# A change to a kernel

A Trainium2 kernel in Tile for eight cores. Each change is traced through the code before it is run; then its result is given, and at the end why.

## The inputs

From the reference program:

~~~python
D_MODEL = 1024
BATCH = 1
SEQ = 512
DEPTH = 1
CHUNK = 64
EPS = 1e-6
HG_HEADS = 8
HG_DK = 128
HG_DV = D_MODEL // HG_HEADS
HG_WIDTH_K = HG_HEADS * HG_DK
HG_WIDTH_V = HG_HEADS * HG_DV
GDN_QK_HEADS = 8
GDN_V_HEADS = 16
GDN_DK = 128
GDN_DV = 128
GDN_WIDTH_K = GDN_QK_HEADS * GDN_DK
GDN_WIDTH_V = GDN_V_HEADS * GDN_DV
CONV_K = 4
D_FF = 2816
IN_SIZES = (HG_WIDTH_K, HG_WIDTH_K, HG_WIDTH_V, HG_WIDTH_V,
            GDN_WIDTH_K, GDN_WIDTH_K, GDN_WIDTH_V, GDN_V_HEADS, GDN_V_HEADS, GDN_WIDTH_V,
            D_MODEL, D_MODEL)
IN_WIDTH = sum(IN_SIZES)
kernel_name = "hgrn2_gdn_gated_macaron_block"
_drawn_inputs = setup_float32
def setup_float32(seed: int = 0) -> dict:
    key = jax.random.key(0)
    ks = jax.random.split(key, 20)
    f32 = jnp.float32
    L = DEPTH
    def dense(k, shape):
        return jax.random.normal(k, shape, f32) * shape[-2] ** -0.5
    def gain(k, shape):
        return 1.0 + 0.05 * jax.random.normal(k, shape, f32)
    A = jax.random.uniform(ks[8], (L, GDN_V_HEADS), f32, 1.0, 16.0)
    dt = jnp.exp(jax.random.uniform(ks[9], (L, GDN_V_HEADS), f32, math.log(1e-3), math.log(1e-1)))
    dt_bias = dt + jnp.log(-jnp.expm1(-dt))
    return {
        "x": jax.random.normal(ks[0], (BATCH, SEQ, D_MODEL), f32),
        "ffn1_norm": gain(ks[1], (L, D_MODEL)),
        "ffn1_w_in": dense(ks[2], (L, D_MODEL, 2 * D_FF)),
        "ffn1_w_out": dense(ks[3], (L, D_FF, D_MODEL)),
        "mix_norm": gain(ks[4], (L, D_MODEL)),
        "w_in": dense(ks[5], (L, D_MODEL, IN_WIDTH)),
        "hgrn_lb_logits": 0.5 * jax.random.normal(ks[6], (L + 1, HG_WIDTH_K), f32),
        "hgrn_out_norm": gain(ks[7], (L, HG_DV)),
        "gdn_conv_w": 0.5 * jax.random.normal(ks[10], (L, CONV_K, 2 * GDN_WIDTH_K + GDN_WIDTH_V), f32),
        "gdn_a_log": jnp.log(A),
        "gdn_dt_bias": dt_bias,
        "gdn_out_norm": gain(ks[11], (L, GDN_DV)),
        "w_branch_hgrn": dense(ks[12], (L, HG_WIDTH_V, D_MODEL)),
        "w_branch_gdn": dense(ks[13], (L, GDN_WIDTH_V, D_MODEL)),
        "w_out": dense(ks[14], (L, D_MODEL, D_MODEL)),
        "ffn2_norm": gain(ks[15], (L, D_MODEL)),
        "ffn2_w_in": dense(ks[16], (L, D_MODEL, 2 * D_FF)),
        "ffn2_w_out": dense(ks[17], (L, D_FF, D_MODEL)),
        "final_norm": gain(ks[18], (D_MODEL,)),
    }
def setup_float32(seed=0):
    import zlib
    import numpy as np
    out = dict(_drawn_inputs(seed))
    spreads = {}
    factors = {'hgrn_lb_logits': 3.155, 'hgrn_out_norm': 3.602, 'gdn_out_norm': 3.592, 'ffn2_norm': 3.122}
    for name, (base, spread) in spreads.items():
        noise = np.random.default_rng([zlib.crc32(name.encode()), seed]).standard_normal(out[name].shape)
        drawn = base * np.exp(spread * noise) if base else spread * noise
        out[name] = __import__('jax').numpy.asarray(drawn.astype(out[name].dtype))
    for name, factor in factors.items():
        out[name] = (out[name] * factor).astype(out[name].dtype)
    return out
def setup_inputs():
    return {k: jnp.asarray(v).astype(jnp.bfloat16) for k, v in setup_float32(0).items()}
~~~

## The kernel

This version passes the check below. Parts that the changes do not touch are left out, as marked.

~~~python
import numpy as np
import ml_dtypes
from concourse import mybir, bass
F32 = mybir.dt.float32
BF = mybir.dt.bfloat16
AF = mybir.ActivationFunctionType
OP = mybir.AluOpType
AX = ("core_a", "core_b", "hbm")
G8 = [list(range(8))]
HALF = 256
NL = 7
OFF = dict(hq=0, hf=1024, hi=2048, hg=3072, gq=4096, gk=5120, gv=6144, ga=8192, gb=8208, gz=8224,
           gh=10272, gg=11296)
# ... lines 14 to 25 left out
def _consts():
    i = np.arange(128)
    P, T = np.meshgrid(i, i, indexing="ij")
# ... lines 29 to 62 left out
class Sched:
    def __init__(self, slots):
        self.free = {}
        self.slots = {k: [0.0] * n for k, n in slots.items()}
        self.live = []
        self.dma = 0.0
        self.n = 0
    def spawn(self, gen, prio=0, t=0.0):
        self.n += 1
        st = dict(g=gen, prio=prio, t=t, join=0.0, eng=None, n=self.n)
        self.live.append(st)
        self.step(st)
    def step(self, st):
        prev, self.cur = getattr(self, "cur", None), st
# ... lines 77 to 80 left out
        self.cur = prev
    def now(self):
        return self.cur["t"]
    def exchange(self, ev, dur):
        t = max(self.now() + 0.6, self.dma)
        self.dma = t + dur
        ev.t = self.dma + 1.3
    def est(self, st):
# ... lines 89 to 93 left out
        eng, dur, acq, rel, par = r
# ... lines 95 to 103 left out
    def run(self):
        while self.live:
# ... lines 106 to 119 left out
            t, st = min(((t, st) for t, st in c if t <= t0 + 0.08), key=lambda q: (q[1]["prio"], q[0], q[1]["n"]))
            eng, dur, acq, rel, par = st["req"]
# ... lines 122 to 133 left out
def S(eng, dur, acq=(), rel=(), par=False):
    return (eng, dur, (acq,) if isinstance(acq, str) else acq, (rel,) if isinstance(rel, str) else rel, par)
def pe(n, cols):
    return n * max(cols, 64) * 0.00046
def dv(n, x=1):
    return 0.08 + n / 960 / x
def ac(n):
    return 0.1 + n / 1200
def kernel(tc, ins, outs):
    nc = tc.nc
    carr, coff = _consts()
    cdram = nc.inline_tensor(carr, name="kconsts")
    pid = nc.sync.partition_id()
    NSEM = 2 * (3 + 1 + 3 + 1 + 1 + 3 + 1)
    with tc.sbuf_pool(name="per", bufs=1) as per, \
            tc.sbuf_pool(name="wk", bufs=2) as wk, \
            tc.psum_pool(name="ps", bufs=1) as ps:
        def P(shape, dt, name):
            return per.tile(shape, dt, name=name)
        def W(shape, dt, name, bufs=2):
            return wk.tile(shape, dt, name=name, tag=name, bufs=bufs)
        def MM(name="mm"):
            return ps.tile([128, 512], F32, name=name, tag="mm", bufs=2)
        def MX(shape, name="mx", dt=F32, tag="mx", bufs=4):
            return ps.tile(shape, dt, name=name, tag=tag, bufs=bufs)
        act = nc.scalar.activation
        V = nc.vector
        PE = nc.tensor
        PL = nc.gpsimd
        HB = HALF + 4
        rh1 = [[P([128, 8, HALF], BF, f"rha{h}{m}") for m in range(3)] for h in range(2)]
        rh2 = ro = rh1
        rx1 = [P([128, 8, HB], BF, f"rx1{h}") for h in range(2)]
        rx2 = rx1
# ... lines 168 to 170 left out
        rf = [t[:].rearrange("p r (b f) -> p r b f", b=2) for t in ryf]
        allr = [t[:] for hh in (rh1,) for l in hh for t in l] + [t[:] for l in (rx1, ryf) for t in l]
        with tc.collective(replica_groups=G8, shared_outs=allr, sems=NSEM) as cc:
            semi = [0]
            def bcast(dst, src, pat):
                s = cc.sems[semi[0]]
                semi[0] += 1
                inc = cc.remote_dma_broadcast_einops(dst, src, remote_sem=s, repeat=pat)
                cc.wait_inc(s, inc, acquire=[dst])
            dma = nc.sync.dma_start
            chain = []
            def cdma(depth=3, **kw):
                i = nc.sync.dma_start(**kw)
                if len(chain) >= depth:
                    tc.add_manual_dep(i.ins, chain[-depth].ins.name,
# ... lines 186 to 191 stand in the diff
            dma(out=xt[:, 0, :], in_=xv[:, 0, :])
            dma(out=xt[:, 1, :], in_=xv[:, 1, :])
            C = P([128, carr.shape[1]], BF, "C")
            dma(out=C[:, 0:256], in_=cdram[:, 0:256])
            def cst(k):
                o, n = coff[k]
# ... lines 198 to 204 stand in the diff
            def load_win(dst, src, ld):
                sv = src[0, :, :].rearrange("(k p) c -> p k c", p=128)
                for k0 in (0, 4):
                    ld(out=dst[:, k0:k0 + 4, 0:352], in_=sv[:, k0:k0 + 4, bass.ds(pid * 352, 352)])
                    ld(out=dst[:, k0:k0 + 4, 352:704], in_=sv[:, k0:k0 + 4, bass.ds(pid * 352 + 2816, 352)])
            load_win(W1, ins["ffn1_w_in"], dma)
# ... lines 211 to 214 left out
            def load_wout(name):
                t = wo
                sv = ins[name][0, :, :].rearrange("(r q) c -> q r c", r=8)
                for m in range(2):
                    cdma(out=t[:, 4 * m:4 * m + 4, 0:2, :],
                         in_=sv[0:256, 4 * m:4 * m + 4, :].rearrange("(p m) r c -> p r m c", m=2))
# ... lines 221 to 262 stand in the diff
                PL.tensor_scalar(out=dst, in0=src, scalar1=mult, scalar2=add, op0=OP.mult, op1=OP.add)
                PL.tensor_tensor(out=dst, in0=dst, in1=mhalf[:, 0:n], op=OP.pow)
            gcol1 = P([128, 8], F32, "gcol1")
            vc = P([128, 31], F32, "vc")
            gnc = P([128, 3], F32, "gnc")
            diag = P([128, 4, 4, 128], BF, "diag")
            bcs = P([128, 260], F32, "bcs")
            lbB = P([128, 128], F32, "lbB")
            nea = P([128, 2], F32, "nea")
            dtb = bcs[:, 258:260]
# ... lines 273 to 275 left out
            u1 = [P([128, 8, HALF], BF, f"u1{h}") for h in range(2)]
            hid = [[P([128, HALF], BF, f"hid{h}{m}") for m in range(3)] for h in range(2)]
            xoT = P([128, 512], BF, "xoT")
            h1 = P([128, 512], F32, "h1")
            u2 = u3 = u1
            xc = P([128, 4, 3 + 512], BF, "xc")
# ... lines 282 to 285 left out
            hfm = P([128, 4, 128], F32, "hfm")
            gab = P([128, 4, 4], F32, "gab")
            Sh = P([128, 128], BF, "Sh")
            Sg = P([128, 2, 128], BF, "Sg")
            kh = P([128, 4, 128], BF, "kh")
            khT = P([128, 4, 128], BF, "khT")
            gg_ = P([128, 4, 2], BF, "gg_")
            beta = P([128, 4, 2], F32, "beta")
            hbeta = P([128, 4, 2], F32, "hbeta")
# ... lines 295 to 297 left out
            kqT = P([128, 4, 256], BF, "kqT")
# ... lines 299 to 303 left out
            wTt = P([128, 4, 2, 128], BF, "wTt")
# ... lines 305 to 322 left out
            gm3 = cst("gmask").rearrange("p (l t) -> p l t", l=7)
            sched = Sched(dict(mm=2, mx=4, po=2, st=2, ft=2, pre=2, hg=2, fin=2, sc=3))
            E = {}
            def ev(*k):
# ... lines 327 to 332 stand in the diff
                yield S("PE", 0.1, "mx")
                pt = MX([128, 32], "ptn", BF)
                PE.transpose(pt[:, 0:8], rows[0:8, :], ident[0:8, 0:8])
                yield S("DVE", 0.1, (), "mx")
                V.tensor_copy(out=gcol1[:], in_=pt[:, 0:8])
# ... lines 338 to 354 stand in the diff
                act(nea[:], bcs[:, 256:258], AF.Exp)
                yield S("DVE", 1.4)
                V.tensor_scalar(out=lbB[:], in0=lbB[:], scalar1=1.0, scalar2=None, op0=OP.add)
                V.reciprocal(lbB[:], lbB[:])
                V.tensor_scalar(out=nea[:], in0=nea[:], scalar1=-1.0, scalar2=None, op0=OP.mult)
# ... lines 360 to 366 stand in the diff
            def g_xown():
                yield S("PE", 0.3, "mx")
                p = MX([128, 512], "pxo", BF)
                for b in range(4):
                    PE.transpose(p[:, b * 128:(b + 1) * 128], xo[:, b, :], ident)
                yield S("DVE", 0.35, (), "mx")
                V.tensor_copy(out=xoT[:], in_=p[:])
            def g_xprep(h):
# ... lines 375 to 392 left out
                for k2 in range(2):
# ... lines 394 to 404 left out
                    else:
                        yield S("ACT", 1.4, (), "mx", par=True)
                        for kk in range(4, 8):
                            act(u1[h][:, kk, :], p[:, kk - 4, :], AF.Copy, scale=gcol1[:, kk:kk + 1])
                yield "J"
                fire("u1", h)
            def wcols(Wt, k, base, m):
# ... lines 412 to 448 stand in the diff
                n = 0
                for m in range(3):
                    pm = 128 if m < 2 else 96
                    yield ev(key, "hid", h, m)
                    yield S("PE", pe(8, HALF), "mm" if m == 0 else ())
# ... lines 454 to 459 left out
            def g_send(h, gc, dst, key):
# ... lines 461 to 470 left out
                for i in range(2):
                    PE.matmul(p[:, i:i + 1], lhsT=sq[:, i * 128:(i + 1) * 128], rhs=ones[:, 0:1],
                              start=True, stop=True)
                yield S("DVE", 0.1, (), "mx")
                V.tensor_scalar(out=hb[:, HALF:HB].bitcast(F32), in0=p[:], scalar1=1.0 / 1024, scalar2=1e-6 / 8,
                                op0=OP.mult, op1=OP.add)
# ... lines 477 to 483 stand in the diff
                V.tensor_reduce(out=ss[:], in_=src[:, :, HALF:HB].bitcast(F32).rearrange("p r b -> p b r"),
                                axis=mybir.AxisListType.X, op=OP.add)
                yield S("POOL", 0.7)
                PL.tensor_tensor(out=ss[:], in0=ss[:], in1=mhalf[:, 0:2], op=OP.pow)
                yield S("DVE", 0.35)
                dg = W([128, 2, 128], BF, "dg")
                V.tensor_mul(dg[:], ident.unsqueeze(1).broadcast_to([128, 2, 128]),
                             ss[:].unsqueeze(2).broadcast_to([128, 2, 128]))
                yield S("PE", 0.12, "mx")
                p = MX([128, HALF], "prs")
                PE.matmul(p[:], lhsT=ones, rhs=dg[:].rearrange("p a b -> p (a b)"), start=True, stop=True)
# ... lines 495 to 504 stand in the diff
                yield from g_ffn_out(h, wo, rh1, "f1", box)
# ... lines 506 to 521 stand in the diff
                for k in range(8):
                    PE.matmul(p[:, 0:HALF], lhsT=Wm[:, k, col:col + 128], rhs=u2[h][:, k, :], start=k == 0,
                              stop=k == 7)
# ... lines 525 to 533 left out
            def g_projt(h):
# ... lines 535 to 548 left out
                fire("pt", h)
            def g_conv_in(h):
                yield ev("u", 1, h)
                sl = slice(3 + h * HALF, 3 + (h + 1) * HALF)
# ... lines 553 to 560 stand in the diff
                yield ev("u", 1, h)
                yield S("PE", pe(8, HALF), "mm")
                p = fm_mm(h, wcol["hq"])
                yield from g_silu(qT[:, hslice(h)], p, HALF, "mm", ("qT", h))
            def g_projb(h):
                yield ev("u", 1, h)
                for i in range(2):
# ... lines 568 to 575 left out
                    sched.spawn(g_silu(G2[:, 2 * h + i, :], p[:, 0:384], 384, "mm", ("G2", 2 * h + i)), 5, sched.now())
                for j, n in enumerate(("gh", "gg")):
                    yield S("PE", pe(8, HALF), "mm")
                    p = fm_mm(h, wcol[n])
                    yield S("ACT", 0.32, (), "mm", par=True)
# ... lines 581 to 630 stand in the diff
                for j in range(2):
                    if j:
                        yield S("PE", 0.25, "mx")
                    p = MX([128, 512], "pE")
                    PE.matmul(p[:], lhsT=lf[:, b, :], rhs=mall[:, j * 512:(j + 1) * 512], start=True, stop=True)
# ... lines 636 to 650 left out
                SC = W([128, 8, 128], BF, "SC", 3)
                for j in range(2):
                    yield S("PE", 0.25, "mx")
                    p = MX([128, 4, 128], "pS")
                    for i in range(4):
                        l = j * 4 + i
                        PE.matmul(p[:, i, :], lhsT=KD[:, l, :] if l < 7 else khT[:, b, :],
                                  rhs=QD[:, l, :] if l < 7 else q, start=True, stop=True)
                    yield S("DVE", 0.6, (), "mx", par=True)
# ... lines 660 to 668 stand in the diff
                yield "J"
                hst[b] = (SC, kd2, Q7, e7)
                fire("sc", b)
            def g_gdn(b):
                yield ev("xc", b // 2)
# ... lines 674 to 682 left out
                ss = W([128, 2], F32, "css", 4)
# ... lines 684 to 691 left out
                V.tensor_scalar(out=kq[:, b, 128:256], in0=s2[:, b, 0:128], scalar1=ss[:, 0:1], scalar2=None,
                                op0=OP.mult)
                V.tensor_scalar(out=kq[:, b, 0:128], in0=s2[:, b, 128:256], scalar1=ss[:, 1:2], scalar2=None,
                                op0=OP.mult)
                yield S("PE", 0.15, "mx")
# ... lines 697 to 708 stand in the diff
                gbf = gb[:].rearrange("p a b -> p (a b)")
                yield S("PE", 0.06, "mx")
                pc = MX([128, 4], "pgc")
                PE.matmul(pc[:, 0:2], lhsT=tri, rhs=gg_[:, b, :], start=True, stop=True)
                PE.matmul(pc[:, 2:4], lhsT=msuf, rhs=gg_[:, b, :], start=True, stop=True)
# ... lines 714 to 777 left out
            def g_inv(b):
                yield ev("A", b)
                A, kbe = gst[b]
                T = W([128, 2, 128], BF, "T", 4)
                U = Ufin[:, b]
                for l in range(NL):
# ... lines 784 to 797 left out
                    pu = MX([128, 2, n], "pU")
                    for hh in range(2):
                        if l == 0:
                            PE.matmul(pu[:, hh, :], lhsT=ident, rhs=ident, start=True, stop=False)
                            PE.matmul(pu[:, hh, :], lhsT=ident, rhs=Z[:, hh, :], start=False, stop=True)
                        else:
# ... lines 804 to 815 stand in the diff
                        for hh in range(2):
                            if l == 0:
                                PE.matmul(pt[:, hh, :], lhsT=ident, rhs=ident, start=True, stop=False)
                                PE.matmul(pt[:, hh, :], lhsT=Z[:, hh, :], rhs=ident, start=False, stop=True)
                            else:
                                PE.matmul(pt[:, hh, :], lhsT=ident, rhs=hv(T[:, hh, :], m, False), start=True,
# ... lines 822 to 833 stand in the diff
                    yield S("PE", pe(2, 128), "mx")
# ... lines 835 to 842 stand in the diff
                yield ev("sc", b)
                if b:
                    yield ev("st", b - 1)
                SC, kd2, Q7, e7 = hst[b]
                yield S("PE", pe(4, 128), "mx")
                pv = MX([128, 2, 128], "pvn")
                for hh in range(2):
# ... lines 850 to 858 stand in the diff
                          skip_group_check=True)
                if b > 0:
                    PE.matmul(po[:, 0, :], lhsT=Q7[:], rhs=Sh[:], start=False, stop=True, skip_group_check=True)
                    for hh in range(2):
                        PE.matmul(po[:, 1 + hh, :], lhsT=qe[:, b, hh, :], rhs=Sg[:, hh, :], start=False, stop=True,
                                  skip_group_check=True)
                for l in range(8):
                    PE.matmul(po[:, 0, :], lhsT=SC[:, l, :], rhs=vh[:, b, :], start=False, stop=True,
                              skip_group_check=True)
                yield "J"
                if b < 3:
                    yield S("PE", pe(2, 128), "mx")
                    pS = MX([128, 2, 128], "pSg")
                    for hh in range(2):
                        PE.matmul(pS[:, hh, :], lhsT=kend[:, b, hh, :], rhs=vn[:, hh, :], start=True, stop=True)
                    yield S("DVE", 0.42, (), "mx", par=True)
                    for hh in range(2):
                        if b == 0:
                            V.tensor_copy(out=Sg[:, hh, :], in_=pS[:, hh, :])
# ... lines 878 to 884 stand in the diff
                sched.spawn(g_fin(b, po), 1, sched.now() + 0.15)
                if b < 3:
# ... lines 887 to 893 stand in the diff
                        V.scalar_tensor_tensor(out=Sh[:], in0=Sh[:], scalar=e7[:], in1=pS[:], op0=OP.mult, op1=OP.add)
                    yield "J"
                fire("st", b)
            def g_fin(b, po):
# ... lines 898 to 900 left out
                ss = W([128, 3], F32, "fss", 2)
# ... lines 902 to 927 left out
            def g_tail(h):
                sl = hslice(h)
# ... lines 930 to 964 left out
                yield S("PE", pe(8, HALF), "mm")
                p = MM("pow")
                for r in range(8):
                    PE.matmul(p[:, 0:HALF], lhsT=wout[:, r, :], rhs=ry[h][:, r, :], start=r == 0, stop=r == 7)
                yield S("DVE", dv(HALF), (), "mm")
# ... lines 970 to 977 stand in the diff
                V.scalar_tensor_tensor(out=h1[:, sl], in0=box[0][:, 0:HALF], scalar=0.25, in1=h1[:, sl], op0=OP.mult,
                                       op1=OP.add)
                yield S("ACT", 0.35, par=True)
                sq = W([128, HALF], BF, "sq")
                act(sq[:], h1[:, sl], AF.Square)
# ... lines 983 to 988 left out
                pt = MX([128, 2, 128], "pft", BF)
# ... lines 990 to 1005 left out
                yield ev("rf", h)
                yield S("DVE", 0.15)
                ss = W([128, 2], F32, "ssf")
                V.tensor_reduce(out=ss[:], in_=rf[h][:, :, :, 128:130].bitcast(F32).rearrange("p r b o -> p b (r o)"),
                                axis=mybir.AxisListType.X, op=OP.add)
# ... lines 1011 to 1023 stand in the diff
            with tc.manual_schedule(engines={EN.PE, EN.Activation, EN.DVE, EN.Pool}):
                sp = sched.spawn
                sp(g_gcol(), 0, 3.0)
# ... lines 1027 to 1033 stand in the diff
                    sp(g_f1out(h), -1 + 0.1 * h)
# ... lines 1035 to 1041 stand in the diff
                    sp(g_projb(h), 6 + h)
                for b in range(4):
                    sp(g_gdn(b), 2 + 0.1 * b)
                    sp(g_pre(b), 2 + 0.1 * b)
                    sp(g_inv(b), 1 + 0.1 * b)
# ... lines 1047 to 1051 left out
~~~

## The check

Each version is built for the chip and then run in the instruction-level simulator with its race detector on. The run must end, and the outputs must be finite and agree with the reference within bounds. A version can fail by a data race, a semaphore race, a deadlock, NaN or inf, wrong values, a read of memory that it has not written, or a refusal by the build. The simulator fills memory that was never written with NaN and refuses most reads of bytes that still belong to an earlier tile. Tile gives a tile its slot at its first write; tiles of one tag take their slots in the order in which the code first writes them, while other ready work may be reordered; a deadlock over slots is found when the kernel is built. The race detector takes semaphore waits and drains, with what follows from them, as order. Queue order serves between TensorE's matmuls and transposes, except in the row-tile case below; on another engine it does not order a compute instruction's write after an earlier compute instruction's read, whatever the distance. It also counts as data races, when nothing orders them, two engines on one PSUM bank and 32-partition quadrant, reads included; two matmuls from different row tiles of one tiling mode into one bank and quadrant; and two Pool instructions in which different Q7 cores both read or both write the same 16 partitions, the cores being counted from each operand's start partition. A wait on an engine's compute instruction covers its earlier compute instructions. Most reads of SBUF or PSUM bytes last written under another tensor's name are refused, padding included.

## Change 1, to the kernel above

~~~diff
--- before.py
+++ after.py
@@ -186,6 +186,7 @@
                                       mybir.DependencyInfo(mybir.DependencyClass.Sync, mybir.DependencyReason.DATA),
                                       reason="bound the DMA queue")
                 chain.append(i)
+                return i
             x = ins["x"]
             xt = P([128, 4, 1024], BF, "xt")
             xv = x[0, :, :].rearrange("(b p) c -> p b c", p=128)
@@ -198,7 +199,7 @@
                 return C[:, o:o + n]
             ident = cst("ident")
             ones = cst("ones")
-            rows = P([31, 128], BF, "rows")
+            rows = P([28, 128], BF, "rows")
             dma(out=rows[0:8, :], in_=ins["ffn1_norm"][0, :].rearrange("(k c) -> k c", c=128))
             W1 = P([128, 8, 704], BF, "W1")
             W2 = W1
@@ -221,42 +222,47 @@
                 cdma(out=t[0:96, :, 2, :], in_=sv[256:352, :, :])
                 return t
             wo1 = load_wout("ffn1_w_out")
-            rv = P([1, 260], BF, "rv")
-            dma(out=rows[8:9, :], in_=ins["mix_norm"][0:1, bass.ds(pid * 128, 128)])
-            dma(out=rows[9:10, :], in_=ins["ffn2_norm"][0:1, bass.ds(pid * 128, 128)])
-            dma(out=rows[10:11, :], in_=ins["final_norm"][:].rearrange("(a c) -> a c", a=1))
-            dma(out=rows[11:12, :], in_=ins["hgrn_out_norm"][0:1, :])
-            dma(out=rows[12:13, :], in_=ins["gdn_out_norm"][0:1, :])
+            rv = P([1, 388], BF, "rv")
             cw = ins["gdn_conv_w"]
-            dma(out=rows[13:17, :], in_=cw[0, :, bass.ds(pid * 128, 128)])
-            dma(out=rows[17:21, :], in_=cw[0, :, bass.ds(pid * 128 + 1024, 128)])
-            dma(out=rows[21:25, :], in_=cw[0, :, bass.ds(pid * 256 + 2048, 128)])
-            dma(out=rows[25:29, :], in_=cw[0, :, bass.ds(pid * 256 + 2176, 128)])
-            for j in range(2):
-                for i in range(2):
-                    dma(out=rows[29 + j:30 + j, i * 64:(i + 1) * 64],
-                        in_=ins["gdn_out_norm"][0:1, :].rearrange("o (v j) -> o j v", j=2)[:, j, :])
-            lbl = ins["hgrn_lb_logits"]
-            dma(out=rv[:, 0:128], in_=lbl[0:1, :])
-            dma(out=rv[:, 128:256], in_=lbl[1:2, :])
-            dma(out=rv[:, 256:258], in_=ins["gdn_a_log"][:, :])
-            dma(out=rv[:, 258:260], in_=ins["gdn_dt_bias"][:, :])
+            small = [
+                lambda: dma(out=rows[8:9, :], in_=ins["mix_norm"][0:1, bass.ds(pid * 128, 128)]),
+                lambda: dma(out=rows[11:12, :], in_=ins["hgrn_out_norm"][0:1, :]),
+                lambda: dma(out=rows[12:16, :], in_=cw[0, :, bass.ds(pid * 128, 128)]),
+                lambda: dma(out=rows[16:20, :], in_=cw[0, :, bass.ds(pid * 128 + 1024, 128)]),
+                lambda: dma(out=rows[20:24, :], in_=cw[0, :, bass.ds(pid * 256 + 2048, 128)]),
+                lambda: dma(out=rows[24:28, :], in_=cw[0, :, bass.ds(pid * 256 + 2176, 128)]),
+                lambda: dma(out=rv[:, 0:256], in_=ins["hgrn_lb_logits"][:, :].rearrange("(o a) b -> o (a b)", o=1)),
+                lambda: dma(out=rv[:, 256:258], in_=ins["gdn_a_log"][:, :]),
+                lambda: dma(out=rv[:, 258:260], in_=ins["gdn_dt_bias"][:, :]),
+                lambda: dma(out=rv[:, 260:388], in_=ins["gdn_out_norm"][0:1, :]),
+                lambda: dma(out=rows[9:10, :], in_=ins["ffn2_norm"][0:1, bass.ds(pid * 128, 128)]),
+                lambda: dma(out=rows[10:11, :], in_=ins["final_norm"][:].rearrange("(a c) -> a c", a=1)),
+            ]
             Wm = P([128, 8, 1540], BF, "Wm")
             wv = ins["w_in"][0, :, :].rearrange("(k p) c -> p k c", p=128)
             segs = [("hf", 128), ("hi", 128), ("ga", 2), ("gb", 2), ("gk", 128), ("gq", 128), ("gv", 256),
                     ("hq", 128), ("hg", 128), ("gz", 256), ("gh", 128), ("gg", 128)]
             wcol, o = {}, 0
+            late = []
             for n, w in segs:
                 wcol[n] = o
-                cdma(out=Wm[:, :, o:o + w], in_=wv[:, :, bass.ds(pid * w + OFF[n], w)])
+                a = dict(out=Wm[:, :, o:o + w], in_=wv[:, :, bass.ds(pid * w + OFF[n], w)])
+                if n in ("hg", "gz", "gh", "gg"):
+                    late.append(a)
+                else:
+                    cdma(2, **a)
+                    for _ in range(2):
+                        if small:
+                            small.pop(0)()
+                if n == "gq":
+                    cdma(2, out=C[:, 256:], in_=cdram[:, 256:])
                 o += w
-            cdma(out=C[:, 256:], in_=cdram[:, 256:])
             wbh = P([128, 8, 128], BF, "wbh")
-            cdma(out=wbh[:], in_=ins["w_branch_hgrn"][0, :, :].rearrange("(k p) c -> p k c", p=128))
+            late.append(dict(out=wbh[:], in_=ins["w_branch_hgrn"][0, :, :].rearrange("(k p) c -> p k c", p=128)))
             wbg = P([128, 8, 2, 128], BF, "wbg")
-            cdma(out=wbg[:], in_=ins["w_branch_gdn"][0, :, :].rearrange("(r p j) c -> p r j c", p=128, j=2))
+            late.append(dict(out=wbg[:], in_=ins["w_branch_gdn"][0, :, :].rearrange("(r p j) c -> p r j c", p=128, j=2)))
             wout = P([128, 8, 128], BF, "wout")
-            cdma(out=wout[:], in_=ins["w_out"][0, :, :].rearrange("(k p) c -> p k c", p=128))
+            late.append(dict(out=wout[:], in_=ins["w_out"][0, :, :].rearrange("(k p) c -> p k c", p=128)))
             mhalf = P([128, 16], F32, "mhalf")
             PL.memset(mhalf[:], -0.5)
             def rsq(dst, src, mult, add, n):
@@ -327,6 +333,15 @@
                 return E.setdefault(k, Ev())
             def fire(*k):
                 ev(*k).t = sched.now()
+            def freer():
+                return "ACT" if sched.free.get("ACT", 0) <= sched.free.get("DVE", 0) else "DVE"
+            def cp(eng, out, src, scale=None):
+                if eng == "ACT":
+                    act(out, src, AF.Copy, scale=1.0 if scale is None else scale)
+                elif scale is None:
+                    V.tensor_copy(out=out, in_=src)
+                else:
+                    V.tensor_scalar(out=out, in0=src, scalar1=scale, scalar2=None, op0=OP.mult)
             def hslice(h):
                 return slice(h * HALF, (h + 1) * HALF)
             def g_gcol():
@@ -338,17 +353,22 @@
             def g_small():
                 yield S("PE", 0.1, "mx")
                 pt2 = MX([128, 32], "ptn2", BF)
-                PE.transpose(pt2[:, 0:31], rows[:, :], ident[0:31, 0:31])
+                PE.transpose(pt2[:, 0:28], rows[:, :], ident[0:28, 0:28])
                 yield S("DVE", 0.3, (), "mx")
-                V.tensor_copy(out=vc[:], in_=pt2[:, 0:31])
+                V.tensor_copy(out=vc[:, 0:28], in_=pt2[:, 0:28])
                 V.tensor_scalar(out=gnc[:, 0:1], in0=vc[:, 11:12], scalar1=0.5, scalar2=None, op0=OP.mult)
-                V.tensor_scalar(out=gnc[:, 1:3], in0=vc[:, 29:31], scalar1=0.5, scalar2=None, op0=OP.mult)
                 fire("vc")
                 yield S("PE", 0.2, "mx")
-                pb = MX([128, 260], "pbc")
-                PE.matmul(pb[:], lhsT=ones[0:1, :], rhs=rv[:, :], start=True, stop=True)
+                pb = MX([128, 262], "pbc")
+                PE.matmul(pb[:, 0:260], lhsT=ones[0:1, :], rhs=rv[:, 0:260], start=True, stop=True)
+                gn = rv[:, 260:388].rearrange("o (v j) -> o j v", j=2)
+                for j in range(2):
+                    for i in range(2):
+                        PE.matmul(pb[64 * i:64 * i + 64, 260 + j:261 + j], lhsT=gn[:, j, :], rhs=ones[0:1, 0:1],
+                                  start=True, stop=True, skip_group_check=True)
                 yield S("DVE", 0.8, (), "mx")
-                V.tensor_copy(out=bcs[:], in_=pb[:])
+                V.tensor_copy(out=bcs[:], in_=pb[:, 0:260])
+                V.tensor_scalar(out=gnc[:, 1:3], in0=pb[:, 260:262], scalar1=0.5, scalar2=None, op0=OP.mult)
                 V.tensor_sub(lbB[:], bcs[:, 128:256], bcs[:, 0:128])
                 yield S("ACT", 0.4)
                 act(lbB[:], lbB[:], AF.Exp)
@@ -360,7 +380,7 @@
                 for tl in range(4):
                     yield S("DVE", 0.5)
                     for j in range(4):
-                        c = 13 + tl * 4 + j
+                        c = 12 + tl * 4 + j
                         V.tensor_scalar(out=diag[:, tl, j, :], in0=ident, scalar1=vc[:, c:c + 1], scalar2=None,
                                         op0=OP.mult)
                 fire("small")
@@ -412,37 +432,49 @@
                 if m == 2:
                     return Wt[:, k, base + 256:base + 352]
                 return Wt[:, k, base:base + 256].rearrange("p (c j) -> p c j", j=2)[:, :, m]
-            def g_act(h, m, pa, pb, rcv, key):
+            def g_act(h, m, pa, pb, rcv, key, rs):
                 pm = 128 if m < 2 else 96
-                yield S("ACT", ac(HALF), "ft")
+                if rs is not None:
+                    yield ev("rs", 2, h)
+                    yield S("DVE", dv(HALF), ("ft", "st"), "mm")
+                    an = W([128, 512], F32, "st")[:, 0:HALF]
+                    V.tensor_mul(an[0:pm, :], pa[0:pm, 0:HALF], rs[0][0:pm, :])
+                    a = an[0:pm, :]
+                else:
+                    a = pa[0:pm, 0:HALF]
+                yield S("ACT", ac(HALF), "ft" if rs is None else ())
                 t = W([128, HALF], F32, "ft")
-                act(t[0:pm, :], pa[0:pm, 0:HALF], AF.Tanh, scale=0.5)
-                yield S("DVE", dv(HALF), (), "mm")
+                act(t[0:pm, :], a, AF.Tanh, scale=0.5)
+                yield S("DVE", dv(HALF), (), "mm" if rs is None else "st")
                 s = W([128, HALF], BF, "fs")
-                V.scalar_tensor_tensor(out=s[0:pm, :], in0=t[0:pm, :], scalar=1.0, in1=pa[0:pm, 0:HALF],
-                                       op0=OP.add, op1=OP.mult)
+                V.scalar_tensor_tensor(out=s[0:pm, :], in0=t[0:pm, :], scalar=1.0, in1=a, op0=OP.add, op1=OP.mult)
+                if rs is not None:
+                    yield S("DVE", dv(HALF, 2))
+                    V.tensor_mul(s[0:pm, :], s[0:pm, :], rs[0][0:pm, :])
                 yield ev(key, "pb", h, m)
                 yield S("DVE", dv(HALF), (), ("mx", "ft"))
                 V.tensor_mul(hid[h][m][0:pm, :], s[0:pm, :], pb[0][0:pm, 0:HALF])
                 yield S("POOL", 0.1)
                 bcast(rcv[h][m][:], hid[h][m][:], "R p f -> S p R f")
                 sched.exchange(ev(key, "hid", h, m), 1.46)
-            def g_ffn_in(h, u, Wt, rcv, key, uev):
+            def g_ffn_in(h, u, Wt, rcv, key, uev, rs=None):
                 yield uev
                 for m in range(3):
                     pm = 128 if m < 2 else 96
-                    yield S("PE", pe(8, HALF), "mm")
-                    pa = MM("pa")
                     for k in range(8):
-                        PE.matmul(pa[0:pm, 0:HALF], lhsT=wcols(Wt, k, 0, m), rhs=u[:, k, :],
-                                  start=k == 0, stop=k == 7)
+                        if k % 4 == 0:
+                            yield S("PE", pe(4, HALF), () if k else "mm")
+                        if k == 0:
+                            pa = MM("pa")
+                        PE.matmul(pa[0:pm, 0:HALF], lhsT=wcols(Wt, k, 0, m), rhs=u(k), start=k == 0, stop=k == 7)
                     pb = []
-                    sched.spawn(g_act(h, m, pa, pb, rcv, key), -2, sched.now() + 0.15)
-                    yield S("PE", pe(8, HALF), "mx")
-                    pb.append(MX([128, 512], "pb"))
+                    sched.spawn(g_act(h, m, pa, pb, rcv, key, rs), sched.cur["prio"] - 1, sched.now() + 0.15)
                     for k in range(8):
-                        PE.matmul(pb[0][0:pm, 0:HALF], lhsT=wcols(Wt, k, 352, m), rhs=u[:, k, :], start=k == 0,
-                                  stop=k == 7)
+                        if k % 4 == 0:
+                            yield S("PE", pe(4, HALF), () if k else "mx")
+                        if k == 0:
+                            pb.append(MX([128, 512], "pb"))
+                        PE.matmul(pb[0][0:pm, 0:HALF], lhsT=wcols(Wt, k, 352, m), rhs=u(k), start=k == 0, stop=k == 7)
                     ev(key, "pb", h, m).t = sched.now() + 0.15
                 fire(key, "indone", h)
             def g_ffn_out(h, wo, rcv, key, box):
@@ -477,7 +509,7 @@
                 yield S("POOL", 0.1)
                 bcast(dst[:].bitcast(F32), hb[:].bitcast(F32), "R p f -> S p R f")
                 sched.exchange(ev("x", key, h), 1.48)
-            def g_recv(h, src, u, key):
+            def g_rs(h, src, key, box):
                 yield ev("x", key, h)
                 yield S("DVE", 0.15)
                 ss = W([128, 2], F32, "ssr")
@@ -495,10 +527,15 @@
                 yield S("ACT", 0.3, (), "mx")
                 rb = W([128, HALF], BF, "rb")
                 act(rb[:], p[:], AF.Copy)
-                for q in range(2):
-                    yield S("DVE", 0.84)
-                    for k in range(4 * q, 4 * q + 4):
-                        V.tensor_mul(u[:, k, :], src[:, k, 0:HALF], rb[:])
+                box.append(rb)
+                fire("rs", key, h)
+            def g_recv(h, src, u, key):
+                box = []
+                yield from g_rs(h, src, key, box)
+                for q in range(4):
+                    yield S("DVE", 0.42)
+                    for k in range(2 * q, 2 * q + 2):
+                        V.tensor_mul(u[:, k, :], src[:, k, 0:HALF], box[0][:])
                 fire("u", key, h)
             def g_f1out(h):
                 box = []
@@ -506,16 +543,25 @@
                 yield ev("vc")
                 sl = hslice(h)
                 yield S("DVE", dv(HALF), (), "mm")
-                V.scalar_tensor_tensor(out=h1[:, sl], in0=box[0][:, 0:HALF], scalar=0.25, in1=xoT[:, sl], op0=OP.mult,
-                                       op1=OP.add)
+                i = V.scalar_tensor_tensor(out=h1[:, sl], in0=box[0][:, 0:HALF], scalar=0.25, in1=xoT[:, sl],
+                                           op0=OP.mult, op1=OP.add)
+                gate.append(i)
                 fire("f1out", h)
                 yield from g_send(h, 8, rx1[h], 1)
+            gate = []
             def g_reload():
                 yield ev("f1", "indone", 0)
                 yield ev("f1", "indone", 1)
-                load_win(W2, ins["ffn2_w_in"], cdma)
                 yield ev("f1out", 0)
                 yield ev("f1out", 1)
+                for n, a in enumerate(late):
+                    i = cdma(2, **a)
+                    if n < 2:
+                        tc.add_manual_dep(i.ins, gate[1].ins.name,
+                                          mybir.DependencyInfo(mybir.DependencyClass.Sync,
+                                                               mybir.DependencyReason.DATA),
+                                          reason="after the first ffn's exchanges")
+                load_win(W2, ins["ffn2_w_in"], cdma)
                 load_wout("ffn2_w_out")
             def fm_mm(h, col):
                 p = MM("pf")
@@ -553,8 +599,9 @@
                 for tl, col in enumerate([wcol["gq"], wcol["gk"], wcol["gv"], wcol["gv"] + 128]):
                     yield S("PE", pe(8, HALF), "mm")
                     p = fm_mm(h, col)
-                    yield S("ACT", 0.32, (), "mm", par=True)
-                    act(xc[:, tl, sl], p, AF.Copy)
+                    e = freer()
+                    yield S(e, 0.33, (), "mm", par=True)
+                    cp(e, xc[:, tl, sl], p)
                 yield "J"
                 fire("xc", h)
             def g_hq(h):
@@ -581,50 +628,47 @@
                     act(tg[:, j, hslice(h)], p, AF.Tanh, scale=0.5)
                 yield "J"
                 fire("tg", h)
-            def g_prep():
-                yield ev("pt", 0)
-                yield ev("pt", 1)
+            def g_prep(h):
+                s = slice(2 * h, 2 * h + 2)
+                yield ev("pt", h)
                 yield ev("small")
-                yield S("ACT", 0.1)
-                act(beta[:], gab[:, :, 2:4], AF.Tanh, scale=0.5)
-                yield S("DVE", 0.4)
-                z = W([128, 4, 2], F32, "z", 1)
-                a = W([128, 4, 2], F32, "za", 1)
-                V.tensor_tensor(out=z[:], in0=gab[:, :, 0:2], in1=dtb.unsqueeze(1).broadcast_to([128, 4, 2]), op=OP.add)
+                z = W([128, 2, 2], F32, "z", 2)
+                a = W([128, 2, 2], F32, "za", 2)
+                yield S("DVE", 0.25)
+                V.tensor_tensor(out=z[:], in0=gab[:, s, 0:2], in1=dtb.unsqueeze(1).broadcast_to([128, 2, 2]), op=OP.add)
                 V.scalar_tensor_tensor(out=a[:], in0=z[:], scalar=-1.0, in1=z[:], op0=OP.mult, op1=OP.max)
-                V.tensor_scalar(out=beta[:], in0=beta[:], scalar1=0.5, scalar2=0.5, op0=OP.mult, op1=OP.add)
-                V.tensor_scalar(out=hbeta[:], in0=beta[:], scalar1=0.5, scalar2=None, op0=OP.mult)
-                yield S("ACT", 0.65, ("st", "st"))
+                yield S("ACT", 0.55, "st")
+                e2 = W([128, 2, 2, 128], F32, "st", 2)
+                act(e2[:, 0], hfm[:, s, :], AF.Exp, scale=-1.0)
+                act(beta[:, s, :], gab[:, s, 2:4], AF.Tanh, scale=0.5)
                 act(a[:], a[:], AF.Exp, scale=-1.0)
-                ea = W([128, 512], F32, "st", 2)
-                eb = W([128, 512], F32, "st", 2)
-                act(ea[:], hfm[:].rearrange("p a b -> p (a b)"), AF.Exp, scale=-1.0)
-                yield S("DVE", 0.65)
-                V.tensor_mul(eb[:].rearrange("p (a b) -> p a b", a=4), ea[:].rearrange("p (a b) -> p a b", a=4),
-                             lbB[:].unsqueeze(1).broadcast_to([128, 4, 128]))
-                yield S("ACT", 3.9)
+                yield S("DVE", 0.55)
+                V.tensor_mul(e2[:, 1], e2[:, 0], lbB[:].unsqueeze(1).broadcast_to([128, 2, 128]))
+                V.tensor_scalar(out=beta[:, s, :], in0=beta[:, s, :], scalar1=0.5, scalar2=0.5, op0=OP.mult,
+                                op1=OP.add)
+                V.tensor_scalar(out=hbeta[:, s, :], in0=beta[:, s, :], scalar1=0.5, scalar2=None, op0=OP.mult)
+                yield S("ACT", 1.95)
                 act(a[:], a[:], AF.Ln, bias=1.0)
-                act(ea[:], ea[:], AF.Ln, bias=1.0)
-                act(eb[:], eb[:], AF.Ln, bias=1.0)
-                yield S("DVE", 0.8, (), ("st", "st"))
+                act(e2[:], e2[:], AF.Ln, bias=1.0)
+                yield S("DVE", 0.6, (), "st")
                 V.scalar_tensor_tensor(out=z[:], in0=z[:], scalar=0.0, in1=a[:], op0=OP.max, op1=OP.add)
-                V.tensor_mul(gg_[:], z[:], nea[:].unsqueeze(1).broadcast_to([128, 4, 2]))
-                fire("gg")
-                V.tensor_sub(lf[:].rearrange("p a b -> p (a b)"), eb[:], ea[:])
-                yield S("ACT", 0.55)
-                act(hfm[:], lf[:], AF.Exp)
-                yield S("DVE", 0.35)
-                V.tensor_scalar(out=kh[:], in0=hfm[:], scalar1=-1.0, scalar2=1.0, op0=OP.mult, op1=OP.add)
-                yield S("PE", 0.25, "mx")
-                p = MX([128, 4, 128], "pkt", BF)
-                for i in range(4):
-                    PE.transpose(p[:, i, :], kh[:, i, :], ident)
-                yield S("ACT", 0.5, (), "mx")
-                act(khT[:], p[:], AF.Copy)
-                fire("kh")
+                V.tensor_mul(gg_[:, s, :], z[:], nea[:].unsqueeze(1).broadcast_to([128, 2, 2]))
+                fire("gg", h)
+                V.tensor_sub(lf[:, s, :], e2[:, 1], e2[:, 0])
+                yield S("ACT", 1.6)
+                act(hfm[:, s, :], lf[:, s, :], AF.Exp)
+                yield S("DVE", 0.25)
+                V.tensor_scalar(out=kh[:, s, :], in0=hfm[:, s, :], scalar1=-1.0, scalar2=1.0, op0=OP.mult, op1=OP.add)
+                yield S("PE", 0.15, "mx")
+                p = MX([128, 2, 128], "pkt", BF)
+                for i in range(2):
+                    PE.transpose(p[:, i, :], kh[:, 2 * h + i, :], ident)
+                yield S("ACT", 0.3, (), "mx")
+                act(khT[:, s, :], p[:], AF.Copy)
+                fire("kh", h)
             hst = {}
             def g_hgrn(b):
-                yield ev("kh")
+                yield ev("kh", b // 2)
                 yield ev("qT", b // 2)
                 yield S("PE", 0.25, ("hg", "sc", "mx"))
                 Et = W([128, 8, 128], BF, "E")
@@ -660,9 +704,9 @@
                     V.tensor_mul(SC[:, j * 4:(j + 1) * 4, :].rearrange("p a b -> p (a b)"),
                                  p[:].rearrange("p a b -> p (a b)"), hmask[:, j * 512:(j + 1) * 512])
                 yield S("DVE", 0.4, (), "hg")
-                kd2 = W([128, 128], BF, "kd2", 4)
+                kd2 = W([128, 128], BF, "kd2", 3)
                 V.tensor_mul(kd2[:], ke[:], kh[:, b, :])
-                Q7 = W([128, 128], BF, "Q7", 4)
+                Q7 = W([128, 128], BF, "Q7", 3)
                 V.tensor_mul(Q7[:], Et[:, 7, :], q)
                 e7 = W([128, 1], F32, "e7", 4)
                 V.tensor_copy(out=e7[:], in_=Et[:, 7, 127:128])
@@ -697,12 +741,13 @@
                 pt = MX([128, 256], "pqk", BF)
                 for j in range(2):
                     PE.transpose(pt[:, j * 128:(j + 1) * 128], kq[:, b, j * 128:(j + 1) * 128], ident)
-                yield S("ACT", 0.3, (), "mx")
-                act(kqT[:, b, :], pt[:], AF.Copy)
+                e = freer()
+                yield S(e, 0.33, (), "mx")
+                cp(e, kqT[:, b, :], pt[:])
                 fire("kqT", b)
             gst = {}
             def g_pre(b):
-                yield ev("gg")
+                yield ev("gg", b // 2)
                 yield S("DVE", 0.2, "pre")
                 gb = W([128, 2, 128], BF, "gb")
                 V.tensor_copy(out=gb[:], in_=gg_[:, b, :].unsqueeze(2).broadcast_to([128, 2, 128]))
@@ -804,12 +849,13 @@
                             PE.matmul(pu[:, hh, :], lhsT=ident, rhs=hv(U[:, hh, :], m, True), start=True, stop=False)
                             PE.matmul(pu[:, hh, :], lhsT=T[:, hh, :], rhs=hv(Z[:, hh, :], m, True), start=False,
                                       stop=True)
-                    yield S("ACT", 0.1 + n / 600, (), "mx", par=True)
+                    e = freer()
+                    yield S(e, 0.1 + n / 550, (), "mx", par=True)
                     if l == 0:
-                        act(U, pu[:], AF.Copy)
+                        cp(e, U, pu[:])
                     else:
-                        act(U.rearrange("p h (c r j) -> p h c r j", r=2, j=m)[:, :, :, 1, :],
-                            pu[:].rearrange("p h (c j) -> p h c j", j=m), AF.Copy)
+                        cp(e, U.rearrange("p h (c r j) -> p h c r j", r=2, j=m)[:, :, :, 1, :],
+                           pu[:].rearrange("p h (c j) -> p h c j", j=m))
                     if l < NL - 1:
                         yield S("PE", pe(4, n), "mx")
                         pt = MX([128, 2, n], "pT")
@@ -822,12 +868,13 @@
                                           stop=False)
                                 PE.matmul(pt[:, hh, :], lhsT=Z[:, hh, :], rhs=hv(T[:, hh, :], m, False), start=False,
                                           stop=True)
-                        yield S("DVE", dv(2 * n), (), "mx", par=True)
+                        e = freer()
+                        yield S(e, 0.1 + n / 550, (), "mx", par=True)
                         if l == 0:
-                            V.tensor_copy(out=T[:], in_=pt[:])
+                            cp(e, T[:], pt[:])
                         else:
-                            V.tensor_copy(out=T[:].rearrange("p h (c r j) -> p h c r j", r=2, j=m)[:, :, :, 0, :],
-                                          in_=pt[:].rearrange("p h (c j) -> p h c j", j=m))
+                            cp(e, T[:].rearrange("p h (c r j) -> p h c r j", r=2, j=m)[:, :, :, 0, :],
+                               pt[:].rearrange("p h (c j) -> p h c j", j=m))
                     yield "J"
                 yield ev("bv", b)
                 if b > 0:
@@ -835,8 +882,9 @@
                     pw = MX([128, 2, 128], "pw")
                     for hh in range(2):
                         PE.matmul(pw[:, hh, :], lhsT=kbe[:, hh, :], rhs=U[:, hh, :], start=True, stop=True)
-                    yield S("ACT", 0.3, (), "mx")
-                    act(wTt[:, b], pw[:], AF.Copy)
+                    e = freer()
+                    yield S(e, 0.33, (), "mx")
+                    cp(e, wTt[:, b], pw[:])
                 fire("inv", b)
             def g_out(b):
                 yield ev("inv", b)
@@ -850,9 +898,10 @@
                     PE.matmul(pv[:, hh, :], lhsT=Ufin[:, b, hh, :], rhs=bv[:, b, hh, :], start=True, stop=b == 0)
                     if b > 0:
                         PE.matmul(pv[:, hh, :], lhsT=wTt[:, b, hh, :], rhs=Sg[:, hh, :], start=False, stop=True)
-                yield S("DVE", dv(256), (), "mx", par=True)
+                e = freer()
+                yield S(e, dv(256), (), "mx", par=True)
                 vn = W([128, 2, 128], BF, "vn")
-                V.tensor_copy(out=vn[:], in_=pv[:])
+                cp(e, vn[:], pv[:])
                 yield S("PE", 0.16 + pe(11, 128), "po")
                 po = MX([128, 3, 128], "po", tag="po", bufs=2)
                 PE.matmul(po[:].rearrange("p a b -> p (a b)"), lhsT=zero[:], rhs=C[:, 0:384], start=True, stop=True,
@@ -878,7 +927,7 @@
                         else:
                             V.scalar_tensor_tensor(out=Sg[:, hh, :], in0=Sg[:, hh, :], scalar=gend[:, b, hh:hh + 1],
                                                    in1=pS[:, hh, :], op0=OP.mult, op1=OP.add)
-                yield S("PE", pe(2, 128), (), "sc")
+                yield S("PE", pe(2, 128))
                 for hh in range(2):
                     PE.matmul(po[:, 1 + hh, :], lhsT=QKL[:, b, hh, :], rhs=vn[:, hh, :], start=False, stop=True,
                               skip_group_check=True)
@@ -887,7 +936,7 @@
                     yield S("PE", pe(1, 128), "mx")
                     pS = MX([128, 128], "pSh")
                     PE.matmul(pS[:], lhsT=kd2[:], rhs=vh[:, b, :], start=True, stop=True)
-                    yield S("DVE", 0.25, (), "mx", par=True)
+                    yield S("DVE", 0.25, (), ("mx", "sc"), par=True)
                     if b == 0:
                         V.tensor_copy(out=Sh[:], in_=pS[:])
                     else:
@@ -970,8 +1019,9 @@
                 V.scalar_tensor_tensor(out=h1[:, sl], in0=p[:, 0:HALF], scalar=0.5, in1=h1[:, sl], op0=OP.mult,
                                        op1=OP.add)
                 yield from g_send(h, 9, rx2[h], 2)
-                yield from g_recv(h, rx2[h], u3[h], 2)
-                yield from g_ffn_in(h, u3[h], W2, rh2, "f2", ev("u", 2, h))
+                rs = []
+                sched.spawn(g_rs(h, rx2[h], 2, rs), sched.cur["prio"] - 1)
+                yield from g_ffn_in(h, lambda k: rx2[h][:, k, 0:HALF], W2, rh2, "f2", ev("x", 2, h), rs)
                 box = []
                 yield from g_ffn_out(h, wo, rh2, "f2", box)
                 yield S("DVE", dv(HALF), (), "mm")
@@ -1011,13 +1061,10 @@
                 yield S("POOL", 0.7)
                 PL.tensor_tensor(out=ss[:], in0=ss[:], in1=mhalf[:, 0:2], op=OP.pow)
                 for i in range(2):
-                    yield S("DVE" if i == 0 else "ACT", 1.0, par=True)
+                    yield S("DVE", 0.45)
                     ob = W([128, 8, 128], BF, "E", 2)
-                    if i == 0:
-                        V.tensor_scalar(out=ob[:], in0=rf[h][:, :, i, 0:128], scalar1=ss[:, i:i + 1], scalar2=None,
-                                        op0=OP.mult)
-                    else:
-                        act(ob[:], rf[h][:, :, i, 0:128], AF.Copy, scale=ss[:, i:i + 1])
+                    V.tensor_scalar(out=ob[:], in0=rf[h][:, :, i, 0:128], scalar1=ss[:, i:i + 1], scalar2=None,
+                                    op0=OP.mult)
                     t0 = (2 * h + i) * 128
                     dma(out=outs[0][0, t0:t0 + 128, :], in_=ob[:].rearrange("p r c -> p (r c)"))
             EN = mybir.EngineType
@@ -1027,7 +1074,7 @@
                 sp(g_xprep(0), 0, 4.0)
                 sp(g_xprep(1), 2, 11.5)
                 for h in range(2):
-                    sp(g_ffn_in(h, u1[h], W1, rh1, "f1", ev("u1", h)), h, 9.0)
+                    sp(g_ffn_in(h, lambda k, h=h: u1[h][:, k, :], W1, rh1, "f1", ev("u1", h)), h, 9.0)
                 sp(g_xown(), 5, 12.0)
                 sp(g_small(), 4, 22.0)
                 for h in range(2):
@@ -1035,7 +1082,8 @@
                     sp(g_recv(h, rx1[h], u2[h], 1), -1 + 0.1 * h)
                     sp(g_projt(h), h)
                 sp(g_reload())
-                sp(g_prep(), 0)
+                for h in range(2):
+                    sp(g_prep(h), h)
                 for h in range(2):
                     sp(g_conv_in(h), 2 + h)
                     sp(g_hq(h), 3 + h)
~~~

### Trace

1. The diff in order.
 - `cdma` returns its instruction. `rows` goes from 31 to 28 rows and `rv` from 260 to 388 columns.
 - The small loads become a list popped between the `Wm` segment loads. Four segments and `wbh`, `wbg`, `wout` go to `late`.
 - `freer` and `cp` are added.
 - `g_small` drops three rows and adds four matmuls into `pb[:, 260:262]`. The `diag` base goes from 13 to 12.
 - `g_act` and `g_ffn_in` take `rs` and a callable `u`, and split the matmul runs in fours.
 - `g_recv` is split into `g_rs` and the multiply.
 - `g_reload` issues `late` behind `gate[1]`.
 - `g_prep` works per half, with tags `z`, `za`, `st`.
 - `kd2` and `Q7` drop to 3 buffers, and the release of `sc` moves.
 - Copies in `g_conv_in`, `g_gdn`, `g_inv` and `g_out` choose ACT or DVE.
 - `g_tail` feeds `rx2` straight to PE. The final scale runs on DVE only.

2. Small loads. Does every row get loaded? The list has 12 entries. The segments not in `late` are hf, hi, ga, gb, gk, gq, gv, hq: eight trips with two pops each, or 16, so the list empties at the sixth. Rows 0:8, 8, 9, 10, 11, 12:16, 16:20, 20:24, 24:28 cover all 28. `rv` gets 0:256, 256:258, 258:260, 260:388. `lbl[0:1, :]` filled 128 columns before, so the logits are [2,128] here; `(o a) b -> o (a b)` lays row 0 then row 1, as before. Complete.

3. Indices into `vc`. The old convolution rows 13 to 28 are now 12 to 27, and `c = 12 + tl * 4 + j` ends at 27. Columns 8, 9, 10, 11 keep their meaning. Columns 28 to 30 stay unwritten, and the printed reader of 29:31 is removed. Old row 12 held the plain gdn norm; no printed line reads that column, though some lines are left out.

4. The new matmuls. `gn[:, j, :]` is [1,64] with step 2: element v is norm[2v+j]. The output is partitions 0:64 or 64:128 of column 260+j, which is what rows 29 and 30 became after the transpose. The start partitions 0 and 64 are legal column positions, and both operands start at partition 0, so there is only one row tile. Does `start=True` damage columns 0:260? The Trainium skill's PSUM page says that it clears bits over the bank and the written quadrants, not data, and no later matmul accumulates into `pb`. The tile takes 262 × 4 = 1048 bytes of a 2048-byte bank. All four (i, j) pairs run, so DVE reads written columns only.

5. Late weights. Could a reader be emitted before the write? Readers of hg, gz, gh, gg sit in `g_projb`, which waits `ev("u", 1, h)`, at priority 6 or 7. `g_reload` emits its DMAs once both `f1out` events fire. For half 1, `u` follows `f1out` 1 through `g_send`. For half 0 the question is whether `u(1,0)` can precede `f1out(1)`. After `f1out(0)` come the send, an exchange of 0.6 + 1.48 + 1.3 in the model, about 2.5 for `g_rs`, and four multiplies of 0.42: roughly 8. Half 1's three hidden exchanges take 1.46 each, about 4.4, plus its output matmuls. The margin is positive in the model, and `g_projt`, `g_conv_in` and `g_hq` come ahead at lower priority numbers. `wbh`, `wbg`, `wout` are needed only in the tail. This rests on model times rather than an event, so it remains the item to weigh.

6. `gate[1]`. Both `gate.append(i)` lines precede their `fire`, so both entries exist. The first two late DMAs wait for that DVE instruction, and the rest hang off `chain[-2]`. Can SP block something the gate needs? The initial loads are traced earlier, broadcasts are issued in the POOL steps, and output DMAs come at the end. The DVE instruction needs `wo`, `xoT` and the first exchanges, and by `ev("vc")` it follows the copy of `vc`, which the initial loads feed. No cycle. The later `load_win(W2, ...)` overwrites `W1` after both `indone` events, so its earlier readers are already traced.

7. FFN2 without normalised input. Algebra: a = pa·r; s = (tanh(a/2)+1)·a·r; hid = s·pb = 2·silu(r·pa)·(r·pb), the same as before with `u3`. `r` is constant down the partitions, since `ones` broadcasts it, and it varies per token column, so it commutes with the contraction. `rs[0]` is read after `ev("rs", 2, h)`, fired after `box.append(rb)`. For m=2 all operands use 96 partitions.

8. Slots in that path. `ft` and `st` are acquired together on the first multiply. `st` is released where `s` is formed, the last reader of `an`; `ft` later. `an` is [128,512] F32 = 2048 bytes, as is `e2` at 2·2·128·4. Could `pa` waiting for `rs` starve `g_rs`? At most two `pa` hold `mm`, so about two `pb` hold `mx` behind them, and four `mx` exist; `g_rs` needs one `mx` and no `mm`. `rb` has two buffers; each key-2 `rb` is written after key 1's multiplies of that half were emitted. No hold-up.

9. PE reading `rx2` directly. `rx2 = rx1` is overwritten by key 2 only, and no later printed broadcast targets it. `bcast` has `cc.wait_inc(s, inc, acquire=[dst])`, so the matmuls follow arrival, as they already do on `rh1`. Is the reuse of `rh1` by the f2 hid broadcast still safe on other cores? Each hid depends on matmuls over all eight received blocks, and each sender sends x2 after its tail reads. The chain is intact.

10. Interleaved accumulation. Splitting k into 0..3 and 4..7 lets other matmuls run between. `pa` and `pb` hold whole banks (2+4+2 = 8), so no foreign `start` clears their bits.

11. `g_prep(h)`. Slices 0:2 and 2:4 are disjoint. `beta` and `hbeta` are written before `fire("gg", h)`, and `lf`, `kh`, `khT` before `fire("kh", h)`; the printed waits use `b // 2`. `e2[:, 1]` is written before the joint Ln. `pkt` transposes fill even bf16 runs.

12. `kd2`, `Q7` with 3 buffers. Block 3 takes block 0's slots. Its `sc` acquisition needs block 0's release, now at the DVE step after the `pSh` matmul that reads `kd2[0]`; `Q7[0]` is not read since `b > 0` fails. Block 3 never releases `sc`, and nobody asks after it.

13. `cp`. Both forms read PSUM and write bf16 SBUF, legal for ACT and DVE, and the chosen `e` is the one passed to `S`. `pu` and `pT` are separate banks, so two engines may read at once; Tile orders ACT and DVE writes into `U` and `T` against PE.

14. Weighing. No step reached a failure. The riskiest new access is the `g_projb` read of late `Wm` columns; `yield ev("u", 1, h)`, behind a full exchange and at priority 6, closes it by model time. The left-out users of `vc` and the events are the remaining doubt. The forecast is a pass.

Verdict before the run: it passes the check (chance of passing: 79 in 100).

### Result

The version passed the check.

## Why change 1 passed

A near version produced NaN or inf:

~~~text
concourse.bass_interp.WorkerFailure: Worker process crashed during simulation: 1 (exit code 1), 2 (exit code 1), 3 (exit code 1), 4 (exit code 1), 5 (exit code 1), 7 (exit code 1)
Worker 1 raised bass_rust.NonfiniteError: ptn2_418 has 128 nan elements, 3.4482758620689653%
(The other workers' errors are in this exception's `raised`, and on stderr.)
~~~

From that version to this one:

~~~diff
--- before.py
+++ after.py
@@ -200,5 +200,5 @@
             ident = cst("ident")
             ones = cst("ones")
-            rows = P([29, 128], BF, "rows")
+            rows = P([28, 128], BF, "rows")
             dma(out=rows[0:8, :], in_=ins["ffn1_norm"][0, :].rearrange("(k c) -> k c", c=128))
             W1 = P([128, 8, 704], BF, "W1")
@@ -228,8 +228,8 @@
                 lambda: dma(out=rows[8:9, :], in_=ins["mix_norm"][0:1, bass.ds(pid * 128, 128)]),
                 lambda: dma(out=rows[11:12, :], in_=ins["hgrn_out_norm"][0:1, :]),
-                lambda: dma(out=rows[13:17, :], in_=cw[0, :, bass.ds(pid * 128, 128)]),
-                lambda: dma(out=rows[17:21, :], in_=cw[0, :, bass.ds(pid * 128 + 1024, 128)]),
-                lambda: dma(out=rows[21:25, :], in_=cw[0, :, bass.ds(pid * 256 + 2048, 128)]),
-                lambda: dma(out=rows[25:29, :], in_=cw[0, :, bass.ds(pid * 256 + 2176, 128)]),
+                lambda: dma(out=rows[12:16, :], in_=cw[0, :, bass.ds(pid * 128, 128)]),
+                lambda: dma(out=rows[16:20, :], in_=cw[0, :, bass.ds(pid * 128 + 1024, 128)]),
+                lambda: dma(out=rows[20:24, :], in_=cw[0, :, bass.ds(pid * 256 + 2048, 128)]),
+                lambda: dma(out=rows[24:28, :], in_=cw[0, :, bass.ds(pid * 256 + 2176, 128)]),
                 lambda: dma(out=rv[:, 0:256], in_=ins["hgrn_lb_logits"][:, :].rearrange("(o a) b -> o (a b)", o=1)),
                 lambda: dma(out=rv[:, 256:258], in_=ins["gdn_a_log"][:, :]),
@@ -354,7 +354,7 @@
                 yield S("PE", 0.1, "mx")
                 pt2 = MX([128, 32], "ptn2", BF)
-                PE.transpose(pt2[:, 0:29], rows[:, :], ident[0:29, 0:29])
+                PE.transpose(pt2[:, 0:28], rows[:, :], ident[0:28, 0:28])
                 yield S("DVE", 0.3, (), "mx")
-                V.tensor_copy(out=vc[:, 0:29], in_=pt2[:, 0:29])
+                V.tensor_copy(out=vc[:, 0:28], in_=pt2[:, 0:28])
                 V.tensor_scalar(out=gnc[:, 0:1], in0=vc[:, 11:12], scalar1=0.5, scalar2=None, op0=OP.mult)
                 fire("vc")
@@ -381,5 +381,5 @@
                     yield S("DVE", 0.5)
                     for j in range(4):
-                        c = 13 + tl * 4 + j
+                        c = 12 + tl * 4 + j
                         V.tensor_scalar(out=diag[:, tl, j, :], in0=ident, scalar1=vc[:, c:c + 1], scalar2=None,
                                         op0=OP.mult)
~~~

The easiest place to break is `rows`. Before the change, `rows` had a plain `gdn_out_norm` in row 12 and its even and odd elements, each set twice, in rows 29 and 30. The change moves that vector to `rv[:, 260:388]`, so no load fills row 12 for it any more. The line that keeps this right is `rows = P([28, 128], BF, "rows")`, with the convolution loads shifted to 12:16, 16:20, 20:24 and 24:28. All 28 rows are then written before `PE.transpose(pt2[:, 0:28], rows[:, :], ident[0:28, 0:28])`, and `c = 12 + tl * 4 + j` reads columns 12 to 27.

The near version kept 29 rows and loaded 8, 9, 10, 11 and then 13:17 onwards, which left row 12 unwritten. The simulator fills unwritten memory with NaN, and the transpose carried that row into column 12 of `ptn2`. The message reports `ptn2_418 has 128 nan elements, 3.4482758620689653%`: 29 × 128 = 3712 elements, and 128 / 3712 is that percentage, so exactly one column is bad. It does not name row 12; the printed loads do.

The rule comes from the check's text, the hole from the code. No printed line uses `vc` column 12 in the near version; the message names `ptn2` itself.

On a chip. No chip run of this version is shown, and a pass in the simulator leaves that open.

The trace in hindsight. The forecast was right. Step 2 decided it, by covering 0:8, 8, 9, 10, 11, 12:16, 16:20, 20:24 and 24:28; step 3 added the shifted index. Step 5 rested on model times, including a guess of about 2.5 for `g_rs`; the pass settles in the simulator that the late `Wm` columns were written before `g_projb` read them. The doubts of steps 3 and 14 about left-out users of `vc` and of the events are settled the same way.

To carry over. When a row is dropped from a packed tile that is consumed whole, check that the tile's size, every remaining load and every later index close the gap, because a whole-tile transpose reads the hole even if nobody uses its column.
